# A change to a kernel

A Trainium2 kernel in raw Bass. Each change is traced through the code before it is run; then its result is given, and at the end why.

## The inputs

From the reference program:

~~~python
D_MODEL = 1024
BATCH = 1
SEQ = 512
DEPTH = 2
MIX_WIDTH = D_MODEL
MLA_HEADS = 8
MLA_NOPE_DIM = 64
MLA_ROPE_DIM = 32
MLA_V_DIM = 64
MLA_Q_LORA = 384
MLA_KV_LORA = 256
MLA_WIDTH = MLA_HEADS * MLA_V_DIM
ROPE_THETA = 10000.0
Q_BLOCK = 128
CONV_CH = MIX_WIDTH - MLA_WIDTH
CONV_GROUPS = 8
CONV_K = 31
IN_COLS = MLA_Q_LORA + MLA_KV_LORA + MLA_ROPE_DIM + 2 * CONV_CH
D_FF = 2816
FFN_CONV_K = 3
EPS = 1e-6
DEPTH_2 = 1
HEAD_DIM = 64
N_HEADS = D_MODEL // HEAD_DIM
NSA_HEADS = N_HEADS // 2
SWA_HEADS = N_HEADS - NSA_HEADS
NSA_KV = 2
NSA_GROUP = NSA_HEADS // NSA_KV
SWA_KV = 2
SWA_GROUP = SWA_HEADS // SWA_KV
MIX_WIDTH_2 = (NSA_HEADS + SWA_HEADS) * HEAD_DIM
SWA_WINDOW = 128
NSA_WINDOW = 512
CMP_LEN = 32
CMP_STRIDE = 16
CMP_HIDDEN = 256
SLC_BLOCK = 64
SLC_TOPK = 16
NSA_BRANCHES = 3
BAND_QBLOCK = 128
SLC_QCHUNK = 64
CONV_WIDTH = 3
RMS_EPS = 1e-6
NEG = -1e30
BIG = 1e9
IN_WIDTH = int(sum(IN_SIZES))
IN_SPLITS = [int(v) for v in np.cumsum(IN_SIZES)[:-1]]
def setup_inputs(seed=0):
    out = dict(first_inputs(seed))
    for name, value in second_inputs(seed + 1).items():
        if name != "x":
            out[name + "_2"] = value
    return out
def setup_inputs(seed=0):
    import zlib
    import numpy as np
    out = dict(_drawn_inputs(seed))
    spreads = {}
    factors = {'g_mix': 5.745,
     'g_q': 8.0,
     'g_kv': 8.0,
     'g_conv_ln': 4.236,
     'b_conv_ln': 3.011,
     'g_ffn': 3.615,
     'b_dw_ffn': 2.997,
     'swa_sinks_2': 5.153,
     'conv_b_2': 3.495,
     'b_dw_conv': 3.233}
    for name, (base, spread) in spreads.items():
        noise = np.random.default_rng([zlib.crc32(name.encode()), seed]).standard_normal(out[name].shape)
        drawn = base * np.exp(spread * noise) if base else spread * noise
        out[name] = __import__('jax').numpy.asarray(drawn.astype(out[name].dtype))
    for name, factor in factors.items():
        out[name] = (out[name] * factor).astype(out[name].dtype)
    return out
~~~

## The kernel

This version passes the check below. Parts that the changes do not touch are left out, as marked.

~~~python
import concourse.bass as bass
from concourse import mybir
from contextlib import ExitStack, contextmanager
import numpy as np
P = 128
D, SEQ, DEPTH = 1024, 512, 2
KD = D // P
NT = SEQ // P
EPS = 1e-6
H, NOPE, ROPE, VD = 8, 64, 32, 64
HQ = NOPE + ROPE
QL, KVL = 384, 256
# ... lines 13 to 20 left out
RAW = 4
# ... lines 22 to 30 left out
SLABS = S_DN + 4 * KD
GROUPS = SLABS // RAW
assert SLABS % RAW == 0 and sum(DN_K) == KF
# ... lines 34 to 62 left out
H2, HD2, KV2 = 8, 64, 2
# ... lines 64 to 68 left out
ROPED = [("kc", 0, 512), ("ks", 0, 768), ("kw", 0, 1024), ("kx", 0, 1816)] + \
    [("qn", j, j * HD2) for j in range(4)] + [("qx", j, 1304 + j * HD2) for j in range(4)]
# ... lines 71 to 73 left out
VG, VG_K = 384 + NG, 2
JS = CL // 2
NV, NCMP = KD // VG_K, 2 * JS // 4
# ... lines 77 to 79 left out
AT2 = {slab: n for n, slab in enumerate(SEQ2)}
T_BANK = (0, 1, 0, 1, 0, 1, 2, 3, 0, 1, 0, 2, 7)
S2_O = len(SEQ2)
assert sorted(SEQ2) == sorted([("t", i) for i in range(len(T_ORDER))] + [("v", i) for i in range(NV)] + [("c", i) for i in range(NCMP)])
# ... lines 84 to 86 left out
    same = [m for m in range(n) if (SEQ2[m][0] == "c") == (SEQ2[n][0] == "c") and (SEQ2[n][0] == "c" or ring2(m) == ring2(n))]
# ... lines 88 to 93 left out
G2 = DEPTH * GROUPS
SC_CMP, SC_SLC, SC_WIN, SC_SWA = range(4)
PAIRS = H2 // 2
# ... lines 97 to 122 left out
NCP = 32
K_EYE, K_CMP, K_DIAG, K_PREV, K_ROWV, K_INVF, K_TURN, K_SIGN, K_COS, K_SIN = (
    0, 128, 256, 384, 512, 637, 638, 639, 640, 1152)
assert K_DIAG == K_CMP + NT * NCP
# ... lines 127 to 129 left out
        self.sem, self.before, self.per = sem, before, per
# ... lines 131 to 134 left out
        self.eng, self.sem, self.base, self.n, self.total = eng, sem, 0, 0, 0
# ... lines 136 to 142 left out
        outer, before = self.base + self.n, self.total
# ... lines 144 to 148 left out
def build(nc, A, out):
# ... lines 150 to 152 left out
    with ctx:
# ... lines 154 to 161 left out
        raw = sb("raw", [P, RAW, SLAB])
# ... lines 163 to 194 left out
        def at(name, shape, off, dt=f32):
# ... lines 196 to 198 left out
        KB = 1024
# ... lines 200 to 234 left out
        ct_all = at("ct_all", [P, NT, PAIRS, P], 38 * KB)
# ... lines 236 to 243 left out
        cs = at("cs", [P, 2, NT * PAIRS, NCP], 28 * KB)
        mixp = at("mixp", [P, KD, SEQ], 0)
        mix = at("mix", [P, KD, SEQ], 68 * KB)
        hid = at("hid", [P, 4, 2 * NCP], 84 * KB)
        kcT = at("kcT", [P, 2 * NCP], 85 * KB)
        vcn = at("vcn", [P, KV2 * HD2], 85 * KB + 512)
        w2k = at("w2k", [P, 2, 2 * HD2], 86 * KB)
        w2v = at("w2v", [P, 2, HD2], 87 * KB)
# ... lines 252 to 262 left out
        raw_ready = [sem(f"raw_ready{i}") for i in range(RAW)]
        def tally(name, before=0, per=0):
            return Tally(sem(name), before, per)
        hi_ready = tally("hi_ready", 0, SLABS)
        lo_ready = tally("lo_ready", RAW, SLABS)
        slab_used = tally("slab_used", 0, SLABS)
# ... lines 269 to 279 left out
        ssq_done = tally("ssq_done", 1, Q_DN)
        sum_hi, sum_lo = tally("sum_hi", 0, 7), tally("sum_lo", 0, 7)
        stat_done = tally("stat_done", 0, 6)
# ... lines 283 to 342 left out
        flat_done = tally("flat_done")
# ... lines 344 to 384 left out
        def slot(n0, k, n):
            return raw[:, n0 % RAW, 0:k * n].rearrange("p (k n) -> p k n", k=k)
# ... lines 387 to 394 left out
        def split_aps(g, n0):
# ... lines 396 to 398 left out
            half = ROPE // 2
            if n0 == S_UQ - 1:
# ... lines 401 to 404 left out
                return [(dst(0, ROPE), src(0, ROPE)), (dst(ROPE, ROPE + half), src(half, ROPE)),
                        (dst(ROPE + half, 2 * ROPE), src(0, half))]
# ... lines 407 to 414 left out
        def _(sp):
            def load(g, n0, dst, src):
                if n0 not in JOINED or isinstance(g, int):
                    sp.wait_ge(lo_ready.sem, g * RAW + (n0 + (n0 + 1 in JOINED and not isinstance(g, int)) - RAW + 1 + lo_ready.before))
                sp.dma_start(dst, src).then_inc(raw_ready[n0 % RAW], 16)
# ... lines 420 to 461 left out
            for p, (kind, i) in enumerate(SEQ2):
                if p == 6:
                    sp.wait_ge(x_done.sem, x_done.at(DEPTH, 0))
                    for dst, t in ((w2k[:, :, 0:HD2], 0), (w2k[:, :, HD2:], 0), (w2v[:, :, :], 1)):
                        sp.dma_start(dst, A["cmp_w2_2"][0, t].rearrange("(m p) n -> p m n", p=P)).then_inc(w2_ready, 16)
                if kind == "t":
# ... lines 468 to 471 left out
                    load(G2, p, slot(p, KD, P)[:, :, 0:HD2], d_in2[:, :, c:c + HD2])
                    sp.dma_start(slot(p, KD, P)[:, :, HD2:P], d_in2[:, :, c + PAIRS * HD2:c + (PAIRS + 1) * HD2])\
# ... lines 474 to 484 left out
            for n, (k0, j) in enumerate([(PAIRS, j) for j in range(4)] + [(0, m // 2) for m in O_ORDER[::2]]):
                to = slot(S2_O + n, PAIRS, 2 * P)
                of = A["w_out_2"][0].rearrange("(z e c p) n -> z e p c n", z=2, e=2, c=PAIRS)[k0 // PAIRS]
                load(G2, S2_O + n, to[0:HD2, :, :], of[0, :, :, j * 2 * P:(j + 1) * 2 * P])
                sp.dma_start(to[HD2:P, :, :], of[1, :, :, j * 2 * P:(j + 1) * 2 * P]).then_inc(o2_ready[n], 16)
# ... lines 490 to 499 left out
        def _(pe):
            mm = nc.tensor.matmul
            def mm3(o, w, m, start, stop):
                (wh, wl), (mh, ml) = w, m
                mm(o, wh, mh, start=start, stop=False)
                mm(o, wh, ml, start=False, stop=False)
                return mm(o, wl, mh, start=False, stop=stop)
            def slab_ready(g, n0):
                pe.wait_ge(lo_ready.sem, g * RAW + (n0 + 1 + lo_ready.before))
            def sum_parts(L, n, of, slot, to=None, start=True, stop=True):
                pe.wait_ge(sum_lo.sem, sum_lo.at(L, n + 1))
                to = STAT if to is None else to
                mm(to[:, :], ones_r[:, :], of[:, slot, 0, :], start=start, stop=False)
                last = mm(to[:, :], ones_r[:, :], of[:, slot, 1, :], start=False, stop=stop)
                if stop:
                    last.then_inc(stat_done.sem, 1)
            def sums(L, n_ready, n_free):
# ... lines 517 to 519 left out
                mm(STAT[:, :], ones[:, :], ssq[:, :], start=True, stop=False)
                pe.wait_ge(ssq_done.sem, ssq_done.at(L, n_ready))
                mm(STAT[:, :], ones[:, :], sq[:, :], start=False, stop=True).then_inc(stat_done.sem, 1)
# ... lines 523 to 540 left out
            def up_slab(g, L, i, s, s0, order, k0, between=None):
# ... lines 542 to 551 left out
                last.then_inc(slab_used.sem, 1)
# ... lines 553 to 555 left out
            def down(g, L, i, s0, xn, behind=None):
                for s in range(8):
# ... lines 558 to 567 left out
                    last.then_inc(slab_used.sem, 1)
                    if behind:
                        behind(s)
            with pe.Fori(0, DEPTH) as L:
                g = L * GROUPS
                for i, (kind, j) in enumerate(IN_ORDER):
# ... lines 574 to 594 left out
                    last.then_inc(slab_used.sem, 1)
                pe.wait_ge(c_copy.sem, c_copy.at(L, KQ + KKV))
                for j in range(H // 2):
# ... lines 598 to 610 left out
                    last.then_inc(slab_used.sem, 1)
# ... lines 612 to 614 left out
                for i in range(H // 2):
# ... lines 616 to 622 left out
                    last.then_inc(kp_done.sem if i < H // 2 - 1 else slab_used.sem, 1)
                def scores(u):
# ... lines 625 to 635 left out
                    for e in range(2):
                        mm(S_B[u % 2][e][:, :], qT[:, 2 * c + e, t * P:(t + 1) * P], kT[:, 2 * c + e, :],
# ... lines 638 to 642 left out
                for t in range(NT):
                    tok = slice(t * P, (t + 1) * P)
# ... lines 645 to 648 left out
                    for k in range(KKV):
                        last = mm3(bank[V_B[t]][:, :], (c_hi[:, KQ + k, tok], c_lo[:, KQ + k, tok]),
                                   [z[:, k, :] for z in w], k == 0, k == KKV - 1)
                    last.then_inc(vp_done.sem if t < NT - 1 else slab_used.sem, 1)
# ... lines 653 to 665 left out
                def values(u):
# ... lines 667 to 670 left out
                    for k in range(NT):
                        for e in range(2):
                            h = 2 * c + e
                            last = mm(O_B[c % 2][e * VD:(e + 1) * VD, t * P:(t + 1) * P], vN[:, k, h * VD:(h + 1) * VD],
# ... lines 675 to 701 left out
                wo(1, 0, KC - 1, KC).then_inc(slab_used.sem, 1)
                for m in range(2, KD - 2):
# ... lines 704 to 706 left out
                    if m % 2 == 1:
                        last.then_inc(slab_used.sem, 1)
# ... lines 709 to 713 left out
                wo(KD - 1, 0, 0, KC).then_inc(slab_used.sem, 1)
                for i, m in enumerate(O_ORDER):
# ... lines 716 to 721 left out
                    last.then_inc(o_even.sem if i % 2 == 0 else slab_used.sem, 1)
# ... lines 723 to 735 left out
            def turned_slab(p, i, between=None):
# ... lines 737 to 755 left out
                last.then_inc(slab_used.sem, 1)
            def value_slab(p, i):
                w = parts2(p, VG_K, VG)
                for t in range(NT):
                    tok = slice(t * P, (t + 1) * P)
                    for kk in range(VG_K):
                        k = i * VG_K + kk
                        last = mm3(VG_B[t][:, 0:VG], (h_hi[:, k, tok], h_lo[:, k, tok]),
                                   (w[0][:, kk, :], w[1][:, kk, :]), k == 0, k == KD - 1)
                last.then_inc(slab_used.sem, 1)
            def hidden_slab(p, i):
# ... lines 767 to 775 left out
                last.then_inc(slab_used.sem, 1)
            def root_columns():
                pe.wait_ge(rr_done.sem, 1)
                for t in range(NT):
                    last = mm(bank[6][:, t:t + 1], zr[0:1, 0, t * P:(t + 1) * P], ones[0:1, 0:1], start=True, stop=True)
                last.then_inc(rcol_mm.sem, 1)
            def cmp_turn(t):
                pe.wait_ge(hidc_done.sem, t + 1)
                for m in range(2):
                    last = nc.tensor.transpose(bank[6 + t][:, m * 2 * NCP:(m + 1) * 2 * NCP], hidc[0:2 * NCP, t, m * P:(m + 1) * P],
                                               const[0:2 * NCP, K_EYE:K_EYE + 2 * NCP])
                last.then_inc(hid_t.sem, 1)
            def cmp_keys():
                pe.wait_ge(w2_ready, 48)
                pe.wait_ge(hid_done.sem, 2)
                for m in range(2):
                    last = mm(bank[4][:, 0:2 * NCP], w2k[:, m, :], hid[:, m, :], start=m == 0, stop=m == 1)
                last.then_inc(kv_mm.sem, 1)
            def cmp_values():
                pe.wait_ge(hid_done.sem, 4)
                pe.wait_ge(sw_done.sem, 9)
                for m in range(2):
                    last = mm(bank[1][0:2 * NCP, 0:HD2], hid[:, 2 + m, :], w2v[:, m, :], start=m == 0, stop=m == 1)
                last.then_inc(kv_mm.sem, 1)
            def half(h):
                return slice(h % 2 * HD2, (h % 2 + 1) * HD2)
            def cmp_scores():
                pe.wait_ge(kv_done.sem, 2)
                pe.wait_ge(rope_done.sem, 8)
                for t in range(NT):
                    for c in range(PAIRS):
                        o = (t % 2 * PAIRS + c) * 2 * NCP
                        last = mm(C_B[t // 2][:, o:o + 2 * NCP], qn[:, c, t * P:(t + 1) * P], kcT[:, :], start=True, stop=True)
                    if t % 2 == 1:
                        last.then_inc(cs_mm.sem, 1)
            def cmp_turned(t):
                pe.wait_ge(coef_done.sem, t // 2 + 1)
                if t >= 2:
                    pe.wait_ge(ct_done.sem, t - 1)
                for c in range(PAIRS):
                    h = (t % 2 * PAIRS + c) * 2
                    last = nc.tensor.transpose(CT_B[t % 2][0:2 * NCP, c * P:(c + 1) * P],
                                               cs[:, t // 2, h:h + 2, :].rearrange("p h n -> p (h n)"), eye)
                last.then_inc(ct_mm.sem, 1)
            def turn_between(k):
                if 3 <= k < 3 + NT:
                    cmp_turned(k - 3)
            for p, (kind, i) in enumerate(SEQ2):
                slab_ready(G2, p)
                if kind == "t":
                    turned_slab(p, i, turn_between if i == len(T_ORDER) - 1 else None)
                elif kind == "v":
                    value_slab(p, i)
                else:
                    hidden_slab(p, i)
                if (kind, i) == ("t", 3):
                    root_columns()
                if (kind, i) == ("t", 6):
                    cmp_turn(0)
                if (kind, i) == ("t", 7):
                    cmp_keys()
                if (kind, i) == ("c", 7):
                    cmp_scores()
                    cmp_turn(1)
                if (kind, i) == ("t", 10):
                    cmp_values()
            pe.wait_ge(sinks_ready, 16)
            def scores2(u):
                b, c, t = UNITS[u]
                q, k = {SC_SLC: (qn, "ks"), SC_WIN: (qn, "kw"), SC_SWA: (qx, "kx")}[b]
                k0, n = keys_of(b, t)
                if u >= 2:
                    pe.wait_ge(e_done.sem, e_done.at(N, 2 * (u - 1)))
                if u == 0:
                    pe.wait_ge(kv_done.sem, 4)
                    pe.wait_ge(sw_done.sem, 10)
                if u == 1:
                    pe.wait_ge(sw_done.sem, 11)
                if b == SC_SWA and t == 0:
                    pe.wait_ge(rope_done.sem, len(ROPED) - PAIRS + 1 + c)
                o = S2_B[u % 2]
                c0 = first_col(b, t)
                for e in range(2):
                    mm(o[e][:, c0:c0 + n * P], q[half(e), c, t * P:(t + 1) * P],
                       k2[k][half(e), k0 * P:(k0 + n) * P], start=True, stop=False)
                for e in range(2):
                    if n == 2 and b == SC_SWA:
                        last = mm(o[e][:, 0:2 * P], eye_b[:, :], band_b[:, :], start=False, stop=True)
                    else:
                        last = mm(o[e][:, c0 + (n - 1) * P:c0 + n * P], eye_b[:, :], band_b[:, P:2 * P], start=False, stop=True)
                    if sink_new(u):
                        last = mm(o[e][:, 2 * P:2 * P + 1], eye, sinks[:, c + PAIRS * e:c + PAIRS * e + 1], start=True, stop=True)
                    last.then_inc(s_done.sem, 1)
            def turn2(u):
                b, c, t = UNITS[u]
                n = keys_of(b, t)[1]
                pe.wait_ge(r_done.sem, r_done.at(N, 2 * (u + 1)))
                for j in range(0, n, 2):
                    hv = HALVES[u] + j // 2
                    if hv >= 2:
                        pe.wait_ge(pt_done.sem, pt_done.at(N, hv - 1))
                    for k in range(j, min(j + 2, n)):
                        for e in range(2):
                            last = nc.tensor.transpose(bank[4 + hv % 2][:, (k % 2 * 2 + e) * P:(k % 2 * 2 + e + 1) * P],
                                                       pr2[:, u % 3, e, k * P:(k + 1) * P], eye)
                    last.then_inc(t_done.sem, 1)
            def values2(u):
                b, c, t = UNITS[u]
                k0, n = keys_of(b, t)
                v0 = {SC_SLC: 0, SC_WIN: 1, SC_SWA: 2}[b] * P
                o = bank[O_BANK[chunk_of(u)]]
# ... lines 887 to 892 stand in the diff
                    for n_ahead in banked_ahead(u):
                        pe.wait_ge(y_done.sem, y_done.at(N, n_ahead))
                    if chunk_of(u) == (SC_WIN, 3):
                        pe.wait_ge(rstd_done.sem, rstd_done.at(N, 3))
                pe.wait_ge(pt_done.sem, pt_done.at(N, HALVES[u + 1]))
                for k in range(n):
                    for e in range(2):
# ... lines 900 to 914 stand in the diff
                w = parts(S2_O + 4 * z + (m // 2 if z == 0 else O_ORDER.index(m) // 2), PAIRS, 2 * P)
                for k in range(k0, k1):
                    kk = k if z else PAIRS + k
                    last = mm3(bank[m][:, :], [p[:, k, m % 2 * P:(m % 2 + 1) * P] for p in w],
                               (h_hi[:, kk, :], h_lo[:, kk, :]), z == 0 and k == 0, z == 1 and k == PAIRS - 1)
                return last
            pe.wait_ge(op_lo.sem, op_lo.at(N, PAIRS))
            for m in range(KD):
                if m % 2 == 0:
                    slab_ready(G2, S2_O + m // 2)
                if m == 6:
                    pe.wait_ge(y_done.sem, y_done.at(N, 7))
                if m == 7:
                    pe.wait_ge(rstd_done.sem, rstd_done.at(N, 4))
                if m == 3:
                    out_part(m, 0, 0, 2)
                    pe.wait_ge(y_done.sem, y_done.at(N, 8))
                    pe.wait_ge(rstd_done.sem, rstd_done.at(N, 3))
                    sum_parts(N, SUM_NSA, s_nsa, 0)
                last = out_part(m, 0, 2 if m == 3 else 0, PAIRS)
                if m % 2 == 1:
                    last.then_inc(slab_used.sem, 1)
            for i, m in enumerate(O_ORDER):
                if i % 2 == 0:
                    slab_ready(G2, S2_O + 4 + i // 2)
                for k in range(PAIRS):
                    if i == 0:
                        pe.wait_ge(op_lo.sem, op_lo.at(N, PAIRS + k + 1))
                    last = out_part(m, 1, k, k + 1)
                last.then_inc(o2_even.sem if i % 2 == 0 else slab_used.sem, 1)
            n_mix = 2 * (PAIRS + 1) + KD - 1
            pe.wait_ge(ssq_done.sem, ssq_done.at(N, n_mix - 1))
            pe.wait_ge(rstd_done.sem, rstd_done.at(N, 4))
            mm(STAT[:, :], ones[:, :], ssq[:, :], start=True, stop=False)
            pe.wait_ge(ssq_done.sem, ssq_done.at(N, n_mix))
            mm(STAT[:, :], ones[:, :], sq[:, :], start=False, stop=False)
            for c in range(2):
                pe.wait_ge(mixsq_done.sem, c + 1)
                last = mm(STAT[:, :], ones[:, :], xsq[:, c, :], start=False, stop=c == 1)
            last.then_inc(stat_done.sem, 1)
            pe.wait_ge(rstd_done.sem, rstd_done.at(N, 5))
            w = [parts(S2_UP + s, KD, P) for s in range(2)]
            for s in range(2):
                slab_ready(G2, S2_UP + s)
                pe.wait_ge(z_done.sem, z_done.at(N, s - 3))
            def up_chunk(s, k):
                last = mm3(bank[s][:, :], (w[s][0][:, k, :], w[s][1][:, k, :]), (h_hi[:, k, :], h_lo[:, k, :]),
                           k == 0, k == KD - 1)
                if k == KD - 1:
                    last.then_inc(slab_used.sem, 1)
            for k in range(KD):
                pe.wait_ge(xsq_done.sem, k + 1)
                last = mm(STAT[:, :], ones[:, :], xsq[:, k % 4, :], start=k == 0, stop=k == KD - 1)
                last.then_inc(xsq_used.sem if k < KD - 1 else stat_done.sem, 1)
                pe.wait_ge(op_lo.sem, op_lo.at(N, KD + k + 1))
                up_chunk(0, k)
                if k >= 4:
                    up_chunk(1, k - 4)
            for k in range(KD - 4, KD):
                up_chunk(1, k)
            for s in range(2, 4):
                up_slab(G2, N, 0, s, S2_UP, range(KD), None)
            with pe.Fori(1, KF // 2) as i:
                up(i + G2, N, i, S2_UP, range(KD))
            with pe.Fori(0, KD // 2 - 1) as i:
                down(i * 2 + G2, N, i, S2_DN, 2 * KD)
            def turn_x(n):
                t, b = divmod(n, 2)
                if n >= 4:
                    pe.wait_ge(xt_done.sem, n - 3)
                for c in range(4):
                    last = nc.tensor.transpose(bank[n % 4][:, c * P:(c + 1) * P], x[:, 4 * b + c, t * P:(t + 1) * P], eye)
                last.then_inc(xt_t.sem, 1)
            pe.wait_ge(x_done.sem, x_done.at(N, 2 * KD))
            pe.wait_ge(zr_done.sem, zr_done.at(N, 2 * KF))
            down(G2 + KD - 2, N, KD // 2 - 1, S2_DN, 2 * KD, lambda s: turn_x(s))
            pe.wait_ge(xt_done.sem, 2 * NT)
            def turn_mix(t, c):
                return nc.tensor.transpose(bank[OUT_B[t][c // 4]][:, c % 4 * P:(c % 4 + 1) * P], mixg[:, c, t * P:(t + 1) * P], eye)
            pe.wait_ge(mixg_done.sem, KD - 1)
# ... lines 995 to 1004 left out
            for t in range(NT):
                tok = slice(t * P, (t + 1) * P)
                mm(STAT[:, t:t + 1], ssq[:, tok], ones[:, 0:1], start=True, stop=False)
                last = mm(STAT[:, t:t + 1], tz[:, 3, tok], ones[:, 0:1], start=False, stop=True)
# ... lines 1009 to 1019 left out
        def _(act):
# ... lines 1021 to 1025 left out
            def split(L, g, n0):
                act.wait_ge(raw_ready[n0 % RAW], (g + (n0 // RAW + 1)) * 16)
                if isinstance(g, int) and g == G2 and SPL <= n0 < S2_O:
# ... lines 1029 to 1033 left out
                    act.wait_ge(slab_used.sem, G2 * RAW + before2(n0) + 1)
                    A_(halves2(n0)[0], raw[:, n0 % RAW, :], ACT.Copy).then_inc(hi_ready.sem, 1)
# ... lines 1036 to 1040 left out
                if n0 >= SPL:
                    act.wait_ge(slab_used.sem, g * RAW + (n0 - SPL + 1))
# ... lines 1043 to 1104 left out
            with link.loop(DEPTH, 5) as L:
                g = L * GROUPS
                for i, (kind, j) in enumerate(IN_ORDER):
# ... lines 1108 to 1117 left out
                    if kind == "c":
                        act.wait_ge(slab_used.sem, g * RAW + (S_IN + i + 1))
# ... lines 1120 to 1153 left out
                for j in range(H // 2):
# ... lines 1155 to 1159 left out
                    act.wait_ge(slab_used.sem, g * RAW + (S_UQ + j + 1))
# ... lines 1161 to 1163 left out
                for i in range(H // 2):
                    if i < H // 2 - 1:
                        act.wait_ge(kp_done.sem, kp_done.at(L, i + 1))
                    else:
                        act.wait_ge(slab_used.sem, g * RAW + (S_UKV + 1))
# ... lines 1169 to 1202 left out
                for t in range(NT):
# ... lines 1204 to 1207 left out
                    else:
                        act.wait_ge(slab_used.sem, g * RAW + (S_UKV + 2))
# ... lines 1210 to 1285 left out
            def step2(n0):
                split(N, G2, n0 + SPL)
                act.wait_ge(slab_used.sem, G2 * RAW + n0 + 1)
            def copied(i):
# ... lines 1290 to 1292 left out
                sc = HD2 ** -0.5 if kind[0] == "q" else 1.0
# ... lines 1294 to 1313 left out
            def hidden_out(t):
                A_(hidc[0:2 * NCP, t, :], bank[6 + t][0:2 * NCP, 0:CHID], ACT.Gelu_apprx_tanh).then_inc(hidc_done.sem, 1)
            def turned_out(t):
                act.wait_ge(hid_t.sem, t + 1)
                for m in range(2):
                    A_(hid[:, 2 * t + m, :], bank[6 + t][:, m * 2 * NCP:(m + 1) * 2 * NCP], ACT.Copy).then_inc(hid_done.sem, 1)
            for p, (kind, i) in enumerate(SEQ2):
# ... lines 1321 to 1333 left out
                if (kind, i) == ("t", 11):
                    act.wait_ge(kv_mm.sem, 2)
                    for e in range(2):
                        A_(vcn[e * NCP:(e + 1) * NCP, e * HD2:(e + 1) * HD2], bank[1][e * NCP:(e + 1) * NCP, 0:HD2],
# ... lines 1338 to 1343 left out
                act.wait_ge(slab_used.sem, G2 * RAW + p + 1)
# ... lines 1345 to 1363 left out
                if (kind, i) == ("t", 7):
                    act.wait_ge(kv_mm.sem, 1)
                    act.wait_ge(flat_done.sem, 2)
                    for e in range(2):
                        A_(kcT[e * HD2:(e + 1) * HD2, e * NCP:(e + 1) * NCP], bank[4][e * HD2:(e + 1) * HD2, e * NCP:(e + 1) * NCP],
# ... lines 1369 to 1371 left out
                if (kind, i) == ("t", 11):
                    for t in range(NT):
                        act.wait_ge(ct_mm.sem, t + 1)
                        A_(ct_all[0:2 * NCP, t, :, :], CT_B[t % 2][0:2 * NCP, :].rearrange("p (c n) -> p c n", c=PAIRS),
                           ACT.Copy).then_inc(ct_done.sem, 1)
            for s in range(len(UNITS) + 2):
# ... lines 1378 to 1404 left out
                if s == U_MID + 6:
                    inv_root(N, 3, 0, H2 * HD2)
# ... lines 1407 to 1412 left out
            inv_root(N, 4, 1, H2 * HD2)
# ... lines 1414 to 1419 left out
            for i, m in enumerate(O_ORDER):
                if i % 2 == 0:
                    act.wait_ge(o2_even.sem, i // 2 + 1)
                else:
                    if i < KD - 1:
                        split(N, G2, S2_O + 4 + i // 2 + SPL)
                    act.wait_ge(slab_used.sem, G2 * RAW + S2_O + 4 + i // 2 + 1)
# ... lines 1427 to 1455 left out
        def _(dve):
# ... lines 1457 to 1460 left out
            def split(g, n0):
                dve.wait_ge(hi_ready.sem, g * RAW + (n0 + 1))
                if isinstance(g, int) and g == G2 and SPL <= n0 < S2_O:
                    hi, lo = halves2(n0)
                    v.tensor_tensor(lo, raw[:, n0 % RAW, :], hi.bitcast(f32), ALU.subtract).then_inc(lo_ready.sem, 1)
# ... lines 1466 to 1485 left out
            for n in range(RAW):
# ... lines 1487 to 1537 left out
            def up(g, L, i, s0, shifts, tap, n_root, ahead=False):
                for j in range(2):
                    for s in (2 * j, 2 * j + 1):
                        if ahead and s == 0:
                            split(g, s0 + s + SPL)
                        dve.wait_ge(slab_used.sem, g * RAW + (s0 + s + 1))
# ... lines 1544 to 1564 left out
            def down2(g, i, splits):
                for s in range(8):
                    if s < splits:
                        split(g, S2_DN + s + SPL)
                    if s % 4 == 3:
                        m = s // 4
                        dve.wait_ge(slab_used.sem, g * RAW + (S2_DN + s + 1))
# ... lines 1572 to 1577 left out
            with link.loop(DEPTH, 2 + KC + 2 * KF) as L:
# ... lines 1579 to 1596 left out
                for i, (kind, j) in enumerate(IN_ORDER):
# ... lines 1598 to 1600 left out
                    if kind == "g":
                        dve.wait_ge(slab_used.sem, g * RAW + (S_IN + i + 1))
# ... lines 1603 to 1609 left out
                    if kind == "r":
                        dve.wait_ge(slab_used.sem, g * RAW + (S_IN + i + 1))
# ... lines 1612 to 1635 left out
                for j in range(H // 2):
                    split(g, S_UQ + j + SPL)
                    dve.wait_ge(slab_used.sem, g * RAW + (S_UQ + j + 1))
# ... lines 1639 to 1708 left out
                for i, m in enumerate(O_ORDER):
                    if i % 2 == 0:
                        dve.wait_ge(o_even.sem, o_even.at(L, i // 2 + 1))
                    else:
                        dve.wait_ge(slab_used.sem, g * RAW + (S_O + 4 + i // 2 + 1))
# ... lines 1714 to 1724 left out
                with dve.Fori(0, KD // 2) as i:
                    for s in range(8):
                        if s % 4 == 3:
                            m = s // 4
                            dve.wait_ge(slab_used.sem, g * RAW + (i * 8 + (S_DN + s + 1)))
# ... lines 1730 to 1740 left out
            def blocks(t):
                src = (kc_rot, vc_raw)[t][:, :].rearrange("p (c j a) -> p a j c", j=CS // 2, a=2)
                for a in range(2):
                    for hd in range(KV2):
                        for e in range(2):
                            v.tensor_copy(xe[a * 64:(a + 1) * 64, t, e * (CS // 2):(e + 1) * (CS // 2), hd * NCP:hd * NCP + NC],
                                          src[hd * 64:(hd + 1) * 64, a, :, e:e + NC])
                for hd in range(KV2):
                    v.memset(xe[:, t, 0:JS, hd * NCP + NC:(hd + 1) * NCP], 0.0)
# ... lines 1750 to 1752 left out
                v.tensor_tensor(xe[:, t, 0:JS, :], xe[:, t, 0:JS, :], pe_cols.to_broadcast([P, JS, 2 * NCP]),
# ... lines 1754 to 1772 left out
            def cmp_front():
                mask = const[:, K_CMP:K_CMP + NT * NCP].rearrange("p (t o c) -> p t o c", t=NT, o=1)
                for z in range(2):
                    dve.wait_ge(cs_mm.sem, z + 1)
                    last = v.tensor_tensor(cs[:, z, :, :].rearrange("p (t h) n -> p t h n", t=2),
                                           C_B[z][:, :].rearrange("p (t h n) -> p t h n", t=2, h=H2),
                                           mask[:, 2 * z:2 * z + 2, :, :].to_broadcast([P, 2, H2, NCP]), ALU.add)
# ... lines 1780 to 1783 left out
                for z in range(2):
                    v.tensor_tensor(cs[:, z, :, :], cs[:, z, :, :],
                                    cm[:, z, :].rearrange("p (h o) -> p h o", o=1).to_broadcast([P, NT * PAIRS, NCP]),
                                    ALU.subtract).then_inc(cs_sub.sem, 1)
            def cmp_back():
# ... lines 1789 to 1801 left out
                for z in range(2):
                    v.tensor_tensor(cs[:, z, :, :], cs[:, z, :, :],
                                    coef[:, z, :].rearrange("p (h o) -> p h o", o=1).to_broadcast([P, NT * PAIRS, NCP]),
                                    ALU.mult).then_inc(coef_done.sem, 1)
            v.memset(kcT[:, :], 0.0).then_inc(flat_done.sem, 1)
            v.memset(vcn[:, :], 0.0).then_inc(flat_done.sem, 1)
# ... lines 1808 to 1937 left out
        def _(pool):
            p = nc.gpsimd
            link = Link(pool, pool_link)
            p.memset(rows[:, :, :], 0.0).then_inc(fixed_p.sem, 1)
            def first(a, b, op):
                p.tensor_tensor(ssq[:, :], a, b, op).then_inc(ssq_done.sem, 1)
            def add(a, n):
                pool.wait_ge(ssq_done.sem, n)
                p.tensor_tensor(ssq[:, :], ssq[:, :], a, ALU.add).then_inc(ssq_done.sem, 1)
            def square(chunk, n):
                pool.wait_ge(ssq_done.sem, n)
                link(p.tensor_tensor(sq[:, :], chunk, chunk, ALU.mult))
                p.tensor_tensor(ssq[:, :], ssq[:, :], sq[:, :], ALU.add).then_inc(ssq_done.sem, 1)
            def square_last(chunk, n):
                pool.wait_ge(ssq_done.sem, n)
                p.tensor_tensor(sq[:, :], chunk, chunk, ALU.mult).then_inc(ssq_done.sem, 1)
            def zero(L, stat):
                pool.wait_ge(stat_done.sem, stat_done.at(L, stat))
                one = ones[:, 0:1].to_broadcast([P, SEQ])
                first(one, one, ALU.subtract)
            def squares(L, n0, count, chunk, ready, stat, whole):
                zero(L, stat)
                for c in range(count):
                    ready(c)
                    (square if whole or c < count - 1 else square_last)(chunk(c), ssq_done.at(L, n0 + c))
            def scaled(L, i, m):
                pool.wait_ge(xf_done.sem, xf_done.at(L, i * 2 + (m + 1)))
                pool.wait_ge(s2_done.sem, s2_done.at(L, i * 2 + m))
                p.tensor_tensor(ssq2[:, :], ssq2[:, :], zr[:, m, :], ALU.add).then_inc(s2_done.sem, 1)
            def squares_down(L, chunk, stat, n0, nx, last):
                if last:
                    one = ones[:, 0:1].to_broadcast([P, SEQ])
                    link(p.tensor_tensor(ssq2[:, :], one, one, ALU.subtract))
                zero(L, stat)
                with link.loop(KD // 2 - 1, 2) as i:
                    for m in range(2):
                        pool.wait_ge(x_done.sem, x_done.at(L, i * 2 + (nx + m + 1)))
                        square(chunk(i, m), ssq_done.at(L, i * 2 + (n0 + m)))
                        if last:
                            scaled(L, i, m)
                for c in range(KD - 2, KD - (not last)):
                    pool.wait_ge(x_done.sem, x_done.at(L, nx + c + 1))
                    square(chunk(KD // 2 - 1, c % 2), ssq_done.at(L, n0 + c))
                    if last:
                        scaled(L, KD // 2 - 1, c % 2)
            pool.wait_ge(fixed.sem, 1)
            with link.loop(DEPTH, KD + 1) as L:
                pool.wait_ge(stat_done.sem, stat_done.at(L, 1))
                pool.wait_ge(ve_done.sem, ve_done.at(L, 1))
                pool.wait_ge(csq_done.sem, csq_done.at(L, 1))
                first(csq[:, 0, :], zr[:, 1, :], ALU.add)
                for c in range(1, KQ):
                    pool.wait_ge(csq_done.sem, csq_done.at(L, c + 1))
                    add(csq[:, c, :], ssq_done.at(L, c))
                pool.wait_ge(stat_done.sem, stat_done.at(L, 2))
                pool.wait_ge(ve_done.sem, ve_done.at(L, 2))
                pool.wait_ge(csq_done.sem, csq_done.at(L, KQ + 1))
                first(csq[:, KQ, :], zr[:, 1, :], ALU.add)
                for c in range(KQ + 1, KQ + KKV):
                    pool.wait_ge(csq_done.sem, csq_done.at(L, c + 1))
                    add(csq[:, c % 4, :], ssq_done.at(L, c))
                def whole(c):
                    pool.wait_ge(tap_done.sem, tap_done.at(L, TAP_ORDER.index((c, TAPS - 1)) + 1))
                pool.wait_ge(stat_done.sem, stat_done.at(L, 3))
                whole(0)
                whole(1)
                first(cacc[:, 0, :], cacc[:, 1, :], ALU.add)
                for c in range(2, KC - 1):
                    whole(c)
                    add(cacc[:, c, :], ssq_done.at(L, Q_CKV + c - 1))
                pool.wait_ge(stat_done.sem, stat_done.at(L, 4))
                pool.wait_ge(cenq_done.sem, cenq_done.at(L, 2))
                first(tz[:, 0, :], tz[:, 1, :], ALU.add)
                for c in range(2, KC):
                    pool.wait_ge(cenq_done.sem, cenq_done.at(L, c + 1))
                    add(tz[:, c, :], ssq_done.at(L, Q_MEAN + c - 1))
                pool.wait_ge(stat_done.sem, stat_done.at(L, 5))
                pool.wait_ge(xs_done.sem, xs_done.at(L, 2))
                first(tz[:, 0, :], tz[:, 1, :], ALU.add)
                for c in range(2, KD):
                    pool.wait_ge(xs_done.sem, xs_done.at(L, c + 1))
# ... lines 2019 to 2024 stand in the diff
            n_mix = 2 * (PAIRS + 1)
            squares(N, n_mix + 1, KD - 2, lambda c: mix[:, O_ORDER[c], :], lambda c: pool.wait_ge(mix_done.sem, c + 1), 4, False)
            squares_down(N, lambda i, m: zr[:, m, :], 5, n_mix + KD, 2 * KD, False)
_INS = ["x", "positions", "g_mix", "w_in", "g_q", "w_uq", "g_kv", "w_ukv", "w_dw_conv", "b_dw_conv", "g_conv_ln",
        "b_conv_ln", "w_o", "g_ffn", "w_up", "w_dw_ffn", "b_dw_ffn", "w_down", "g_final", "w_in_2", "w_out_2",
        "attn_pre_norm_2", "attn_post_norm_2", "nsa_out_norm_2", "swa_out_norm_2", "cmp_pos_2", "cmp_w1_2",
        "cmp_w2_2", "swa_sinks_2", "ffn_pre_norm_2", "ffn_post_norm_2", "w_up_2", "conv_w_2", "conv_b_2",
        "w_down_2"]
def constants():
    k = np.zeros((P, KCOLS), np.float32)
    r = np.arange(P)
    k[:, K_EYE:K_EYE + P] = np.eye(P)
    k[:, K_DIAG:K_DIAG + P] = np.where(r[None, :] > r[:, None], -1e30, 0)
    k[:, K_PREV:K_PREV + P] = np.where(r[None, :] <= r[:, None], -1e30, 0)
    ends = np.arange(NC) * CS + CL - 1
    for t in range(NT):
        k[:, K_CMP + t * NCP:K_CMP + t * NCP + NC] = np.where(ends[None, :] <= t * P + r[:, None], 0, -1e30)
        k[:, K_CMP + t * NCP + NC:K_CMP + (t + 1) * NCP] = -1e30
    k[:, K_ROWV] = r >= CL - 1
    i = np.arange(ROPE // 2, dtype=np.float32)
    inv = (1.0 / (np.float32(10000.0) ** (i * 2 / np.float32(ROPE)))).astype(np.float32)
    k[:, K_INVF] = np.tile(inv, 8)
    k[0:32, K_TURN] = 0.25
    k[96:128, K_TURN] = 0.25
    k[:, K_SIGN] = 1
    k[48:64, K_SIGN] = -1
    k[64:80, K_SIGN] = -1
    half = HD2 // 2
    inv = (np.float32(10000.0) ** (-np.arange(half, dtype=np.float32) / np.float32(half))).astype(np.float32)
    a = np.arange(SEQ, dtype=np.float32)[None, :] * np.tile(inv, P // half)[:, None]
    k[:, K_COS:K_COS + SEQ] = np.cos(a)
    k[:, K_SIN:K_SIN + SEQ] = np.sin(a) * np.where(r % HD2 < half, -1, 1)[:, None]
    return k
def kernel(**inputs):
    import concourse.bacc as bacc
    from concourse.bass_utils import run_bass_kernel_spmd
    nc = bacc.Bacc("TRN2", target_bir_lowering=False, num_devices=1)
    arrays = {n: np.ascontiguousarray(inputs[n]) for n in _INS}
    arrays["consts"] = constants()
    aps = {n: nc.dram_tensor(f"in_{n}", a.shape, mybir.dt.from_np(a.dtype), kind="ExternalInput").ap()
           for n, a in arrays.items()}
    out = nc.dram_tensor("out", (1, SEQ, D), mybir.dt.float32, kind="ExternalOutput").ap()
    build(nc, aps, out)
    r = run_bass_kernel_spmd(nc, [{f"in_{n}": a for n, a in arrays.items()}], core_ids=[0])
    return r.results[0]["out"]
~~~

## The check

Each version is built for the chip and then run in the instruction-level simulator with its race detector on. The run must end, and the outputs must be finite and agree with the reference within bounds. A version can fail by a data race, a semaphore race, a deadlock, NaN or inf, wrong values, a read of memory that it has not written, or a refusal by the build. The simulator fills memory that was never written with NaN and refuses most reads of bytes that still belong to an earlier tile.

## Change 1, to the kernel above

~~~diff
--- before.py
+++ after.py
@@ -887,6 +887,7 @@
                 tok = slice(t * P, (t + 1) * P)
                 if u == 0:
                     pe.wait_ge(ct_done.sem, NT)
+                    pe.wait_ge(flat_done.sem, 3)
                 if t == 0 and b != SC_WIN:
                     if chunk_of(u) == (SC_SWA, 0):
                         pe.wait_ge(sw_done.sem, len(ROPED))
@@ -900,15 +901,16 @@
                         last = mm(o[half(e), tok], v2[:, k0 + k, v0 + e * HD2:v0 + (e + 1) * HD2], pt2[:, u % 2, 2 * k + e, :],
                                   start=b != SC_WIN and k == 0, stop=b == SC_SWA and k == n - 1)
                 if b == SC_WIN:
-                    last = mm(o[:, tok], vcn[0:2 * NCP, :], ct_all[0:2 * NCP, t, c, :], start=False, stop=True)
+                    for e in range(2):
+                        last = mm(o[half(e), tok], vcn[:, e * HD2:(e + 1) * HD2], ct_all[:, t, c, :], start=False, stop=True)
                 last.then_inc(o_done.sem, 1)
             for s in range(len(UNITS) + 3):
                 if s < len(UNITS):
                     scores2(s)
+                if s >= 3:
+                    values2(s - 3)
                 if 2 <= s < len(UNITS) + 2:
                     turn2(s - 2)
-                if s >= 3:
-                    values2(s - 3)
                 if s == U_MID + 5:
                     sums(N, PAIRS + 1, 2)
             def out_part(m, z, k0, k1):
@@ -2019,6 +2021,8 @@
                     add(tz[:, c % 4, :], ssq_done.at(L, Q_VAR + c - 1))
                 squares_down(L, lambda i, m: x[:, bass.ds(i * 2 + m, 1), :].rearrange("p a n -> p (a n)"), 6, Q_O + 1, KD, True)
             N = DEPTH
+            pool.wait_ge(slab_used.sem, G2 * RAW + AT2["c", NCMP - 1] + 1)
+            p.memset(ct_all[2 * NCP:P, :, :, :], 0.0).then_inc(flat_done.sem, 1)
             squares(N, 1, PAIRS, lambda c: yw[:, c, :], lambda c: pool.wait_ge(y_done.sem, y_done.at(N, CHUNKS.index((SC_SWA, c)) + 1)), 2, False)
             squares(N, PAIRS + 2, PAIRS, lambda c: yn[:, c, :],
                     lambda c: pool.wait_ge(y_done.sem, y_done.at(N, CHUNKS.index((SC_WIN, c)) + 1)), 3, True)
~~~

### Trace

1. The diff, hunk by hunk.
- Hunk 1: in `values2` at u == 0, PE gains `wait_ge(flat_done.sem, 3)`.
- Hunk 2a: the compressed-branch matmul (K=64, M=128) becomes two matmuls, each K=128 and M=64, into `o[half(e), tok]`. They read all 128 partitions of `vcn` and `ct_all`.
- Hunk 2b: `values2(s - 3)` moves ahead of `turn2(s - 2)` on PE; touches `pt_done`, `o_done`, `r_done`, `t_done`.
- Hunk 3: Pool waits on `slab_used`, zeroes `ct_all[64:128]` and increments `flat_done` by 1.

2. Increments of `flat_done`. DVE has `v.memset(kcT[:, :], 0.0).then_inc(flat_done.sem, 1)` followed by the same for `vcn`. Pool now adds a third. The new PE wait is for 3, the sum of all printed increments, so it is met only when all three memsets are complete.

3. The older wait. ACT at `("t", 7)` runs `act.wait_ge(flat_done.sem, 2)` before writing `kcT`. Can the Pool increment be one of those two? Pool first waits `slab_used >= G2*RAW + AT2["c", NCMP-1] + 1`. That is the last `hidden_slab`.
- `cmp_scores` hangs on `("c", 7)` and waits for `kv_done` 2, the two `kcT` copies made at ACT's `("t", 7)`. `cmp_keys` at PE's `("t", 7)` feeds them, so `("t", 7)` precedes `("c", 7)` in `SEQ2`.
- The compress input is 32 × 64 = 2048 rows by 256 hidden columns, for two tensors. With CL = 32, JS = 16 and NCMP = 2·16 // 4 = 8, so the last c slab is `("c", 7)`.
- The increment for slab `("c", 7)` is issued before `cmp_scores` waits on `kv_done`, so `kv_done` does not order it. The order has to come from elsewhere.

4. Does another chain put the Pool increment behind the two DVE memsets? PE's slab p = AT2["c", 7] begins with `slab_ready(G2, p)`, which waits on `lo_ready` for that slab. `lo_ready` is incremented by DVE's `split`.
- The two memsets stand at lines 1806–1807, ahead of lines 1808–1937, which are left out and hold DVE's second-stage calls.
- The Trainium skill's PSUM page calls the VectorE queue strict FIFO. The Trainium skill's VectorE page warns that consecutive DVE operations do not give visibility without a semaphore or an intervening operation.
- Another chain runs through ACT. It executes `wait_ge(flat_done.sem, 2)` in its step for `("t", 7)`. ACT's `split` for a later slab increments `hi_ready`, DVE waits on that for `lo_ready`, and PE waits on `lo_ready`.
- ACT splits SPL slabs ahead (`split(N, G2, n0 + SPL)`). The split for `("c", 7)` follows the wait only if the two slabs lie more than SPL apart. `SEQ2` and SPL are left out, so this chain cannot be confirmed.
- In time, the memsets finish many slabs before the Pool wait is met. The suspicion stays possible and is not shown.

5. Bytes of the memset. `ct_all` lies at 38 KB, with 4·4·128·4 B = 8 KiB per partition, so 38–46 KB on partitions 64–127. `mixp` (0–16 KB), `cs` (28 KB + 2·16·32·4 B = 32 KB), `mix` (68 KB on) and `vcn` (85.5 KB) are clear of it. Other `at` lines are left out.
- The Pool wait covers the PE reads of the hidden slabs, which read an earlier tenant such as `xe_hi` if it shares those bytes.
- ACT writes only `ct_all[0:2 * NCP, ...]`, which is disjoint in partitions.
- The operand is SBUF starting at partition 64, legal for GpSimd.

6. New reads. `vcn[64:128]` is written by the full-tile memset, and `ct_all[64:128]` by Pool. Both are covered by `flat_done` 3. Rows 0–63 are covered by `ct_done` NT and `kv_done` 4 at u == 0.

7. Values. For e = 0 the weights are `vcn[:, 0:64]`, with rows 0–31 holding data and the rest zero. For e = 1 they are columns 64–127, with rows 32–63 holding data. The extra rows add 0 × 0, so the sum matches the old one.
- The output partitions 0–63 and 64–127 are column tiles of one row tile, like the loop above them.
- The flags stay `start=False, stop=True`, and each half receives one stop.
- `o_done` rides on the second matmul. The Trainium skill's TensorE page states that matmuls complete in program order.

8. Reorder. `values2(u)` at s = u + 3 waits for `pt_done` HALVES[u+1], which needs `turn2(u)`, issued at s = u + 2.
- First trip s = 3: `values2(0)`, then `turn2(1)`.
- Last trip s = len + 2: `values2(len-1)` alone.
- `turn2(u+1)` only moves later, so no new dependence on it arises unless `banked_ahead` or `rstd_done` 3 need it. Those waits refer to earlier chunks, and their consumers' lines are left out.
- Copies into `pt2[:, (u+1) % 2]` use the other slot from `values2(u)`. `o_done` now comes earlier, which closes no cycle.

9. Pool's neighbours. Its wait needs only the projection slabs, and the `squares` that follow wait on `y_done` from attention, which comes later. `ssq` is untouched. No cycle forms.

10. Weighing. No fault is certain on the printed lines. The possible one is the second engine on `flat_done` against ACT's wait for 2. It is held off by Pool's `slab_used` wait, through a chain that is only partly printed. The riskiest new access is the Pool memset of `ct_all[64:128]`. It is ordered after the hidden slabs by that wait and before PE's read by `pe.wait_ge(flat_done.sem, 3)`. A pass is the likeliest outcome, with a semaphore race next.

Verdict before the run: it passes the check (chance of passing: 62 in 100).

### Result

The version failed with a data race.

~~~text
RaceCondition: Serialization hazard (Pool instruction with Q7 core 0 writing SBUF partitions 64-79 then Pool instruction with Q7 core 4 writing SBUF partitions 64-79): the earlier instruction is Pool instruction #94 and engine Pool is only synchronized with Pool instructions through #93 when the current instruction issues; two Q7 cores both reading, or both writing, the same 16 SBUF partitions at the same time can corrupt data and hang the Pool engine (seen on trn2 hardware). Make the Pool engine wait for the earlier instruction's completion before it issues the current one.
Earlier instruction:
I-10132 :  PL Memset wait:S[slab_used]>=230 out=[dt.float32@ct_all_87_set+131072:[[2048, 64], [1, 2048]]] mode=Const constant=0  update:S[flat_done]++1
Current instruction:
I-10134 :  PL TensorTensor wait:S[stat_done]>=14 out=[dt.float32@ssq_set:[[512, 128], [1, 512]]] in=[dt.float32@ones_set:[[128, 128], [0, 512]], dt.float32@ones_set:[[128, 128], [0, 512]]] op=AluOpType.subtract  update:S[ssq_done]++1
~~~

## Trying a fix

The message is a hazard between two Pool instructions. Number 94 is the added `p.memset(ct_all[2 * NCP:P, :, :, :], 0.0)`, which starts at partition 64 and covers 64. Pool cores are counted from the start partition of the operand, so core 0 writes 64-79. The next Pool instruction is the subtract of `zero`, called by the first `squares` after the loop. It writes `ssq` from partition 0 over 128, so core 4 writes 64-79. The two tiles need not share bytes: the same 16 partitions suffice. Its wait, `stat_done` at least 14, does not cover the memset, and the `flat_done` increment is awaited on PE only. Pool must itself wait for the memset's completion. A wait for 3 on `flat_done`, directly after the memset, supplies that: the printed increments are two from DVE and one from Pool. No other printed Pool compute instruction slices the partitions of its operands.

~~~diff
--- before.py
+++ after.py
@@ -2024,4 +2024,5 @@
             pool.wait_ge(slab_used.sem, G2 * RAW + AT2["c", NCMP - 1] + 1)
             p.memset(ct_all[2 * NCP:P, :, :, :], 0.0).then_inc(flat_done.sem, 1)
+            pool.wait_ge(flat_done.sem, 3)
             squares(N, 1, PAIRS, lambda c: yw[:, c, :], lambda c: pool.wait_ge(y_done.sem, y_done.at(N, CHUNKS.index((SC_SWA, c)) + 1)), 2, False)
             squares(N, PAIRS + 2, PAIRS, lambda c: yn[:, c, :],
~~~

The count of 3 cannot be reached without the memset's own increment, so the subtract on `ssq` issues after its completion. The DVE memsets wait on nothing in this Pool section, so no cycle arises. What remains are faults the first may have hidden: ACT's wait for 2 on `flat_done` against the Pool increment, and the swapped `values2` and `turn2` against the left-out consumers. Both rest on unseen lines, yet a pass is more likely. Chance of passing: 73 in 100.

The patched version passed the check.

The pass confirms that the wait for 3 orders the pair; no chip ran the patched version. It cures the fault: the printed DVE lines supply only two increments of `flat_done`, so the third has to be the memset's. That count rests on the left-out lines holding no further increment. It gives up the overlap of the memset with the subtract into `ssq`, and also ties Pool to the two DVE memsets. The swap of `values2` and `turn2` passed with the rest but was not tested alone.

## Why change 1 failed

The rule that decides the case is that two Q7 cores must not both read, or both write, the same 16 partitions at once, and the message states it. Consecutive Pool instructions are no barrier between the cores, so program order alone does not keep them apart. Before the change the printed Pool operands all start at partition 0, so each partition kept one core. The message reports corruption and hangs on trn2.

The trace in hindsight. Step 9 visited the pair and closed it with "`ssq` is untouched. No cycle forms." Neither point settles the hazard: the step tested shared bytes and deadlock, not partitions shared between cores. It also took `squares` to start with waits on `y_done`; the printed `squares` calls `zero` first, which waits on `stat_done` alone. Step 5 noted "SBUF starting at partition 64, legal for GpSimd" without asking which cores serve an offset operand or what follows it unwaited. Step 10 carried the gap over and named a semaphore race as the likeliest failure.

Step 3's order of `("t", 7)` before `("c", 7)` rests on `cmp_scores` waiting on `kv_done`, whose increments are left out. No run reported the semaphore race suspected in steps 3 and 4, and the patched version keeps both the Pool increment and `act.wait_ge(flat_done.sem, 2)`. Such an increment is safe when it is ordered after that wait or after the two DVE increments; which of these orders holds cannot be read from the printed lines. The counts 38–46 KB, 32 KB and 85.5 KB hold; NCMP = 8 rests on CL = 32, inferred from `CMP_LEN`.

To carry over. When a change makes two Pool compute instructions start at different partitions, check whether different Q7 cores then both read, or both write, the same 16 partitions. If they do, a wait or an explicit drain must order the completion of the earlier instruction before Pool issues the later one, even when the two buffers share no bytes.
